# A change to a kernel

A Trainium2 kernel in Tile for eight cores. Each change is traced through the code before it is run; then its result is given, and at the end why.

## The inputs

From the reference program:

~~~python
D_MODEL = 1024
BATCH = 1
SEQ = 2048
DEPTH = 1
PLE_DIM = 256
MIX_WIDTH = D_MODEL
HEAD_DIM = 64
ATT_WIDTH = MIX_WIDTH // 2
N_ATT_HEADS = ATT_WIDTH // HEAD_DIM
SG_WIDTH = MIX_WIDTH - ATT_WIDTH
N_SG_GROUPS = 8
SG_GROUP_DIM = SG_WIDTH // N_SG_GROUPS
CHUNK = 128
Q_BLOCK = 128
D_FF = 4 * D_MODEL
IN_PROJ_WIDTH = 3 * ATT_WIDTH + N_ATT_HEADS + 2 * SG_WIDTH
EPS = 1e-6
kernel_name = "hybrid_fox_gmlp_sandwich_ple"
_drawn_inputs = setup_float32
def setup_float32(seed: int = 0) -> dict:
    key = jax.random.key(0)
    ks = jax.random.split(key, 24)
    n = jax.random.normal
    f32 = jnp.float32
    def gain(k, shape):
        return 1.0 + 0.05 * n(k, shape, f32)
    x = n(ks[0], (BATCH, SEQ, D_MODEL), f32)
    p = n(ks[1], (DEPTH, BATCH, SEQ, PLE_DIM), f32)
    w_in = n(ks[2], (DEPTH, D_MODEL, IN_PROJ_WIDTH), f32) * D_MODEL ** -0.5
    f_bias = (jnp.linspace(1.0, 5.0, N_ATT_HEADS, dtype=f32)[None, :]
              + 0.1 * n(ks[3], (DEPTH, N_ATT_HEADS), f32))
    sg_ln_g = gain(ks[4], (DEPTH, SG_WIDTH))
    sg_ln_b = 0.02 * n(ks[5], (DEPTH, SG_WIDTH), f32)
    sg_w = n(ks[6], (DEPTH, N_SG_GROUPS, CHUNK, CHUNK), f32) * CHUNK ** -0.5
    sg_b = 1.0 + 0.02 * n(ks[7], (DEPTH, N_SG_GROUPS, CHUNK), f32)
    att_out_g = gain(ks[8], (DEPTH, ATT_WIDTH))
    sg_out_g = gain(ks[9], (DEPTH, SG_WIDTH))
    w_out = n(ks[10], (DEPTH, MIX_WIDTH, D_MODEL), f32) * MIX_WIDTH ** -0.5
    pre_mix_g = gain(ks[11], (DEPTH, D_MODEL))
    post_mix_g = gain(ks[12], (DEPTH, D_MODEL))
    pre_ffn_g = gain(ks[13], (DEPTH, D_MODEL))
    post_ffn_g = gain(ks[14], (DEPTH, D_MODEL))
    w_ff1 = n(ks[15], (DEPTH, D_MODEL, D_FF), f32) * D_MODEL ** -0.5
    w_ff2 = n(ks[16], (DEPTH, D_FF, D_MODEL), f32) * D_FF ** -0.5
    ple_w = n(ks[17], (DEPTH, PLE_DIM, D_MODEL), f32) * PLE_DIM ** -0.5
    ple_gate_w = n(ks[18], (DEPTH, D_MODEL, D_MODEL), f32) * D_MODEL ** -0.5
    ple_gate_b = 0.02 * n(ks[19], (DEPTH, D_MODEL), f32)
    return {"x": x, "p": p, "w_in": w_in, "f_bias": f_bias,
            "sg_ln_g": sg_ln_g, "sg_ln_b": sg_ln_b, "sg_w": sg_w, "sg_b": sg_b,
            "att_out_g": att_out_g, "sg_out_g": sg_out_g, "w_out": w_out,
            "pre_mix_g": pre_mix_g, "post_mix_g": post_mix_g,
            "pre_ffn_g": pre_ffn_g, "post_ffn_g": post_ffn_g,
            "w_ff1": w_ff1, "w_ff2": w_ff2,
            "ple_w": ple_w, "ple_gate_w": ple_gate_w, "ple_gate_b": ple_gate_b}
def setup_float32(seed=0):
    import zlib
    import numpy as np
    out = dict(_drawn_inputs(seed))
    spreads = {}
    factors = {'sg_ln_g': 25.573, 'sg_ln_b': 59.997, 'sg_b': 45.445, 'ple_gate_b': 29.08}
    for name, (base, spread) in spreads.items():
        noise = np.random.default_rng([zlib.crc32(name.encode()), seed]).standard_normal(out[name].shape)
        drawn = base * np.exp(spread * noise) if base else spread * noise
        out[name] = __import__('jax').numpy.asarray(drawn.astype(out[name].dtype))
    for name, factor in factors.items():
        out[name] = (out[name] * factor).astype(out[name].dtype)
    return out
def setup_inputs():
    return {k: jnp.asarray(v).astype(jnp.bfloat16) for k, v in setup_float32(0).items()}
~~~

## The kernel

This version passes the check below.

~~~python
import numpy as np
from concourse import bass, mybir
from concourse.libnrt import PhysicalAddress, get_dma_mask_from_physical, logical_to_physical_core_id
BF = mybir.dt.bfloat16
F32 = mybir.dt.float32
AF = mybir.ActivationFunctionType
ALU = mybir.AluOpType
AX = mybir.AxisListType
GROUP = [list(range(8))]
EPS = 1e-6
NORM_MAX = 192.0
DECAY_HI = 56.0
DECAY_LO = 25.0
def input_shard_spec():
    return {}
def kernel(tc, ins, outs):
    nc = tc.nc
    pool_cm = tc.sbuf_pool(name="sb", bufs=1)
    pool = pool_cm.__enter__()
    psum_cm = tc.psum_pool(name="ps", bufs=1)
    psum = psum_cm.__enter__()
    E = mybir.EngineType
    ms = tc.manual_schedule(engines={E.PE, E.Activation, E.SP, E.DVE, E.Pool})
    def T(name, shape, dt, off, bufs=1):
        return pool.tile(shape, dt, name=name, tag=name, offset=off, bufs=bufs)
    O_WOUT, O_FF1, O_GATE, O_PLEW, O_BC = 0, 16384, 81920, 98304, 102400
    O_MISC, O_X, O_PLEV, O_H, O_A, O_B = 110592, 115200, 119296, 123392, 131584, 172672
    wout = T("wout", [128, 8, 1024], BF, O_WOUT)
    wff1 = T("wff1", [128, 8, 4096], BF, O_FF1)
    plew = T("plew", [128, 2, 1024], BF, O_PLEW)
    pmg = T("pmg", [128, 1024], BF, O_BC)
    pfg = T("pfg", [128, 1024], BF, O_BC + 2048)
    gbb = T("gbb", [128, 1024], BF, O_BC + 4096)
    lng = T("lng", [128, 512], BF, O_BC + 6144)
    lnb = T("lnb", [128, 512], BF, O_BC + 7168)
    mo = [O_MISC]
    def M(name, shape, dt):
        n = int(np.prod(shape[1:])) * (2 if dt == BF else 4)
        n = (n + 31) // 32 * 32
        t = T(name, shape, dt, mo[0])
        mo[0] += n
        assert mo[0] <= O_X, mo[0]
        return t
    ident = M("ident", [128, 128], BF)
    tri = M("tri", [128, 128], F32)
    onesf = M("onesf", [128, 128], F32)
    halff = M("halff", [128, 128], F32)
    cols = M("cols", [128, 32], BF)
    fbias = M("fbias", [128, 8], BF)
    e0 = M("e0", [128, 128], BF)
    st = M("st", [128, 64], F32)
    p_t = M("p_t", [128, 2, 256], BF)
    pT = M("pT", [128, 2, 2, 128], BF)
    x = T("x", [128, 2, 1024], BF, O_X)
    plev = T("plev", [128, 2, 1024], BF, O_PLEV)
    aT = T("aT", [128, 8, 256], BF, O_H)
    qk_send = T("qk_send", [128, 8, 256], BF, O_H + 4096)
    w_in = T("w_in", [128, 8, 2568], BF, O_A)
    G = O_GATE
    vf_send_f = T("vf_send", [128, 8, 68], F32, G)
    vf_send = vf_send_f[:].bitcast(BF)
    u_t = T("u_t", [128, 2, 512], BF, G + 2176)
    vg_t = T("vg_t", [128, 2, 512], BF, G + 4224)
    sgw = T("sgw", [128, 8, 128], BF, G + 6272)
    sgwT = T("sgwT", [128, 8, 128], BF, G + 8320)
    ysg = T("ysg", [128, 2, 512], BF, G + 10368)
    ysT = T("ysT", [128, 4, 256], BF, G + 12416)
    gpre, gffn, sgb, gato, gsgo = (cols[:, 0:8], cols[:, 8:16], cols[:, 16:24], cols[:, 24:28], cols[:, 28:32])
    y_send = [T("y_send0", [128, 8, 64], BF, G + 14464), T("y_send1", [128, 8, 64], BF, G)]
    qk_all = T("qk_all", [128, 8, 256], BF, O_B)
    vf_all_f = T("vf_all", [128, 8, 68], F32, O_B + 4096)
    vf_all = vf_all_f[:].bitcast(BF)
    qk2 = T("qk2", [128, 8, 256], BF, O_B + 6272)
    W = T("W", [128, 16, 16], F32, O_B + 10368)
    y_rcv = [T("y_rcv0", [128, 8, 64], BF, O_B + 11392), T("y_rcv1", [128, 8, 64], BF, O_B + 12416)]
    O_V = O_B + 13440
    vps, vo = [], O_V
    for b in range(16):
        if b == 14:
            vo = O_A + 32768
        vps.append(T("vp%d" % b, [128, b + 1, 65], BF, vo))
        vo += ((b + 1) * 130 + 31) // 32 * 32
    NP = 4
    O_P = O_V + 14016
    O_AS = O_P + 2048 * NP
    aTn = T("aTn", [128, 8, 256], BF, O_P)
    ms.__enter__()
    pid = nc.scalar.partition_id()
    loads = []
    def after(d, other):
        tc.add_manual_dep(d.ins, other.ins.name,
                          mybir.DependencyInfo(mybir.DependencyClass.Sync, mybir.DependencyReason.DATA),
                          reason="pace")
    def load(out, in_, lag=2, hold=None):
        d = nc.sync.dma_start(out=out, in_=in_)
        if len(loads) >= lag:
            after(d, loads[-lag])
        if hold is not None:
            after(d, hold)
        loads.append(d)
        return d
    win_src = ins["w_in"][0].rearrange("(k p) c -> p k c", p=128)
    def load_win(c0, c1, k0=0, k1=8, lag=2):
        load(w_in[:, k0:k1, c0:c1], win_src[:, k0:k1, c0:c1], lag=lag)
    for t in range(2):
        nc.scalar.dma_start(out=x[:, t, :], in_=ins["x"][0, bass.ds(pid * 128 + t * 1024, 128), :])
    rows1 = T("rows1", [8, 128], BF, O_V + 6400)
    rows2 = T("rows2", [24, 128], BF, O_V + 6656)
    nc.sync.dma_start(out=rows1[:], in_=ins["pre_mix_g"][0].rearrange("(k p) -> k p", p=128))
    load_win(1024, 1544, 0, 2)
    nc.sync.dma_start(out=fbias[:], in_=ins["f_bias"][0:1, :].broadcast_to([128, 8]))
    nc.sync.dma_start(out=rows2[0:8, :], in_=ins["pre_ffn_g"][0].rearrange("(k p) -> k p", p=128))
    nc.sync.dma_start(out=rows2[8:16, :], in_=ins["sg_b"][0])
    for k in (2, 4, 6):
        load_win(1024, 1544, k, k + 2, lag=9)
    nc.sync.dma_start(out=rows2[16:20, :], in_=ins["att_out_g"][0].rearrange("(k p) -> k p", p=128))
    nc.sync.dma_start(out=rows2[20:24, :], in_=ins["sg_out_g"][0].rearrange("(k p) -> k p", p=128))
    for c0 in (2056, 1544):
        for k2 in range(2):
            load_win(c0, c0 + 512, 4 * k2, 4 * k2 + 4, lag=3)
    load_win(0, 256, lag=3)
    load_win(512, 768, lag=3)
    nc.sync.dma_start(out=sgw[:], in_=ins["sg_w"][0].rearrange("g t s -> t g s"))
    for tl, nm, n in ((lng, "sg_ln_g", 512), (lnb, "sg_ln_b", 512)):
        nc.sync.dma_start(out=tl[:], in_=ins[nm][0:1, :].broadcast_to([128, n]))
    load_win(256, 512, lag=3)
    load_win(768, 1024, lag=3)
    pid_s = nc.sync.partition_id()
    for t in range(2):
        nc.sync.dma_start(out=p_t[:, t, :], in_=ins["p"][0, 0, bass.ds(pid_s * 128 + t * 1024, 128), :])
    load(plew[:], ins["ple_w"][0].rearrange("(k p) c -> p k c", p=128))
    wout_src = ins["w_out"][0].rearrange("(k p) c -> p k c", p=128)
    for c in (2, 3, 0, 1):
        load(wout[:, 2 * c:2 * c + 2, :], wout_src[:, 2 * c:2 * c + 2, :])
    load(pmg[:], ins["post_mix_g"][0:1, :].broadcast_to([128, 1024]))
    ff1_src = ins["w_ff1"][0].rearrange("(k p) c -> p k c", p=128)
    for c in range(2):
        load(wff1[:, :, c * 256:(c + 1) * 256], ff1_src[:, :, c * 256:(c + 1) * 256])
    nc.gpsimd.memset(ident[:], 0.0)
    nc.gpsimd.affine_select(out=ident[:], in_=ident[:], pattern=[[-1, 128]], compare_op=ALU.not_equal, fill=1.0, base=0, channel_multiplier=1)
    mhalf = st[:, 60:61]
    nc.gpsimd.memset(mhalf, -0.5)
    nc.gpsimd.memset(vf_send, 1.0)
    nc.gpsimd.memset(onesf[:], 1.0)
    def rstd(dst, src):
        nc.gpsimd.tensor_scalar(out=dst, in0=src, scalar1=EPS, scalar2=None, op0=ALU.add)
        nc.gpsimd.tensor_tensor(out=dst, in0=dst, in1=mhalf, op=ALU.pow)
    def sumsq(out, in_, n, acc):
        nc.vector.scalar_tensor_tensor(out=out, in0=in_, scalar=1.0 / n, in1=in_, op0=ALU.mult, op1=ALU.mult, accum_out=acc)
    def psg(name):
        return psum.tile([128, 512], F32, name=name, tag="g", bufs=2)
    def psgb(name, k):
        return psum.tile([128, k, 128], BF, name=name, tag="g", bufs=2)
    def psS(name):
        return psum.tile([128, 2, 512], F32, name=name, tag="S", bufs=2)
    junk0 = T("junk0", [128, 1024], BF, O_V + 4096)
    rx = st[:, 2:4]
    zz = T("zz", [128, 512], BF, O_V + 9216)
    blk = M("blk", [128, 2], BF)
    fg = M("fg", [128, 8], F32)
    fgi = M("fgi", [128, 2], mybir.dt.int32)
    nc.vector.memset(zz[:], 0.0)
    wm = psS("wm")
    def warm(n):
        for i in range(n):
            nc.tensor.matmul(wm[:, 0, :], zz[:, 0:128], zz[:], start=True, stop=True)
    warm(8)
    pr = psum.tile([128, 8], BF, name="pr", tag="acc0", bufs=1)
    nc.tensor.transpose(pr[:], rows1[:], ident[0:8, 0:8])
    nc.vector.tensor_copy(cols[:, 0:8], pr[:])
    for t in range(2):
        nc.scalar.activation(junk0[:], x[:, t, :], AF.Square, scale=1.0 / 32.0, accum_out=st[:, t:t + 1])
        rstd(rx[:, t:t + 1], st[:, t:t + 1])
        for k2 in range(2):
            pt = psgb("pt", 4)
            for k in range(4):
                kk = 4 * k2 + k
                nc.tensor.transpose(pt[:, k, :], x[:, t, kk * 128:(kk + 1) * 128], ident[:])
            nc.vector.tensor_tensor(out=aT[:, 4 * k2:4 * k2 + 4, t * 128:(t + 1) * 128], in0=pt[:],
                                    in1=gpre[:, 4 * k2:4 * k2 + 4].unsqueeze(2).broadcast_to([128, 4, 128]), op=ALU.mult)
            warm(2)
    nc.gpsimd.memset(halff[:], 1.0)
    nc.gpsimd.affine_select(out=halff[:], in_=halff[:], pattern=[[0, 128]], compare_op=ALU.is_ge, fill=0.0, base=31, channel_multiplier=-1)
    nc.gpsimd.affine_select(out=tri[:], in_=onesf[:], pattern=[[1, 128]], compare_op=ALU.is_ge, fill=0.0, base=0, channel_multiplier=-1)
    nc.gpsimd.memset(blk[:], 0.0)
    nc.gpsimd.memset(blk[0:64, 0:1], 1.0)
    nc.gpsimd.memset(blk[64:128, 1:2], 1.0)
    nc.gpsimd.memset(e0[:], 0.0)
    nc.gpsimd.memset(e0[0:1, :], 1.0)
    pf = psum.tile([128, 2, 8], F32, name="pf", tag="acc0", bufs=1)
    fl = st[:, 16:32].rearrange("p (t h) -> p t h", t=2)
    fe = st[:, 32:48].rearrange("p (t h) -> p t h", t=2)
    def v_proj(t):
        pv = psg("pv")
        for k in range(8):
            nc.tensor.matmul(pv[:], aT[:, k, t * 128:(t + 1) * 128], w_in[:, k, 1024:1536], start=k == 0, stop=k == 7)
        return pv
    def v_evict(t, pv):
        nc.vector.tensor_scalar(out=vf_send[:, :, t * 66:t * 66 + 64], in0=pv[:].rearrange("p (h d) -> p h d", h=8),
                                scalar1=rx[:, t:t + 1], scalar2=None, op0=ALU.mult)
    rbc = T("rbc", [128, 256], F32, O_V + 7168)
    prb = psum.tile([128, 256], F32, name="prb", tag="acc1", bufs=1)
    dgs = [T("dg%d" % t, [128, 128], F32, O_V + 8192 + 512 * t) for t in range(2)]
    pv0 = v_proj(0)
    for t in range(2):
        for k in range(8):
            nc.tensor.matmul(pf[:, t, :], aT[:, k, t * 128:(t + 1) * 128], w_in[:, k, 1536:1544], start=k == 0, stop=k == 7)
    pv1 = v_proj(1)
    for t in range(2):
        nc.vector.tensor_scalar(out=dgs[t][:], in0=ident[:], scalar1=rx[:, t:t + 1], scalar2=None, op0=ALU.mult)
    v_evict(0, pv0)
    for t in range(2):
        nc.vector.scalar_tensor_tensor(out=fl[:, t, :], in0=pf[:, t, :], scalar=rx[:, t:t + 1], in1=fbias[:], op0=ALU.mult, op1=ALU.add)
    nc.vector.scalar_tensor_tensor(out=fe, in0=fl, scalar=-1.0, in1=fl, op0=ALU.mult, op1=ALU.max)
    nc.scalar.activation(fe, fe, AF.Exp, scale=-1.0)
    nc.scalar.activation(fe, fe, AF.Ln, bias=1.0)
    v_evict(1, pv1)
    for t in range(2):
        nc.tensor.matmul(prb[:, t * 128:(t + 1) * 128], onesf[:], dgs[t][:], start=True, stop=True)
    nc.vector.tensor_copy(rbc[:], prb[:])
    lfs = vf_send_f[:, :, 66:68]
    nc.vector.scalar_tensor_tensor(out=lfs.rearrange("p h t -> p t h"), in0=fl, scalar=0.0, in1=fe, op0=ALU.min, op1=ALU.subtract)
    with tc.collective(replica_groups=GROUP, shared_outs=[vf_all_f[:]], sems=1, stream="vf") as cc:
        (recv,) = cc.sems
        cc.remote_dma_broadcast_einops(vf_all_f[:], vf_send_f[:], remote_sem=recv, rearrange="R p S t -> S p R t")
        cc.wait_inc(recv, 16, acquire=[vf_all_f[:]])
    for k2 in range(4):
        nc.vector.tensor_tensor(out=aTn[:, 2 * k2:2 * k2 + 2, :], in0=aT[:, 2 * k2:2 * k2 + 2, :], in1=rbc[:].unsqueeze(1).broadcast_to([128, 2, 256]), op=ALU.mult)
    def sg_weights():
        pr2 = psum.tile([128, 24], BF, name="pr2", tag="acc1", bufs=1)
        nc.tensor.transpose(pr2[:], rows2[:], ident[0:24, 0:24])
        nc.vector.tensor_copy(cols[:, 8:32], pr2[:])
        pw = psgb("pw", 8)
        for g in range(8):
            nc.tensor.transpose(pw[:, g, :], sgw[:, g, :], ident[:])
        nc.vector.tensor_copy(sgwT[:], pw[:])
        nc.gpsimd.affine_select(out=sgwT[:], in_=sgwT[:], pattern=[[0, 8], [1, 128]], compare_op=ALU.is_ge, fill=0.0, base=0, channel_multiplier=-1)
    def uv(c, dst, t):
        pu = psg("pu")
        for k in range(8):
            nc.tensor.matmul(pu[:], aT[:, k, t * 128:(t + 1) * 128], w_in[:, k, c:c + 512], start=k == 0, stop=k == 7)
        act = nc.scalar.activation(dst[:, t, :], pu[:], AF.Gelu_apprx_tanh, scale=rx[:, t:t + 1])
        return act
    bsts = [T("bst%d" % t, [128, 8], F32, O_V + 6144 + 64 * t) for t in range(2)]
    def ln_a(t):
        nc.vector.bn_stats(out=bsts[t][:, 0:6], in_=vg_t[:, t, :])
        nc.vector.bn_aggr(out=bsts[t][:, 6:8], in_=bsts[t][:, 0:6])
        rstd(bsts[t][:, 7:8], bsts[t][:, 7:8])
    def ln_b(t):
        bst = bsts[t]
        nc.vector.tensor_scalar(out=vg_t[:, t, :], in0=vg_t[:, t, :], scalar1=bst[:, 6:7], scalar2=bst[:, 7:8], op0=ALU.subtract, op1=ALU.mult)
        nc.vector.tensor_tensor(out=vg_t[:, t, :], in0=vg_t[:, t, :], in1=lng[:], op=ALU.mult)
        nc.vector.tensor_tensor(out=vg_t[:, t, :], in0=vg_t[:, t, :], in1=lnb[:], op=ALU.add)
    def sg_mix(t):
        pm = psg("pm")
        for g in range(8):
            nc.tensor.matmul(pm[:, g * 64:(g + 1) * 64], sgwT[:, g, :], vg_t[:, t, g * 64:(g + 1) * 64], start=True, stop=True)
        ys3 = ysg[:, t, :].rearrange("p (g d) -> p g d", g=8)
        nc.vector.tensor_tensor(out=ys3, in0=pm[:].rearrange("p (g d) -> p g d", g=8), in1=sgb.unsqueeze(2).broadcast_to([128, 8, 64]), op=ALU.add)
        nc.vector.tensor_tensor(out=ysg[:, t, :], in0=ysg[:, t, :], in1=u_t[:, t, :], op=ALU.mult)
    def sg_norm(t):
        if t == 0:
            sumsq(u_t[:, t, :], ysg[:, t, :], 512, st[:, 4 + t:5 + t])
        else:
            nc.scalar.activation(u_t[:, t, :], ysg[:, t, :], AF.Square, scale=float(512 ** -0.5), accum_out=st[:, 4 + t:5 + t])
        rstd(st[:, 6 + t:7 + t], st[:, 4 + t:5 + t])
    def sg_scale(t):
        nc.vector.tensor_scalar(out=ysg[:, t, :], in0=ysg[:, t, :], scalar1=st[:, 6 + t:7 + t], scalar2=None, op0=ALU.mult)
    pys = {}
    def sg_transpose_mm(t):
        pys[t] = psgb("py", 4)
        for k in range(4):
            nc.tensor.transpose(pys[t][:, k, :], ysg[:, t, k * 128:(k + 1) * 128], ident[:])
    def sg_transpose_ev(t):
        nc.vector.tensor_tensor(out=ysT[:, :, t * 128:(t + 1) * 128], in0=pys[t][:], in1=gsgo.unsqueeze(2).broadcast_to([128, 4, 128]), op=ALU.mult)
    def ple_t(t):
        pp = psgb("pp", 2)
        for k in range(2):
            nc.tensor.transpose(pp[:, k, :], p_t[:, t, k * 128:(k + 1) * 128], ident[:])
        nc.vector.tensor_copy(pT[:, t, :, :], pp[:])
    def ple_m(t, big):
        for n in range(2):
            for k in range(2):
                nc.tensor.matmul(big[n], pT[:, t, k, :], plew[:, k, n * 512:(n + 1) * 512], start=k == 0, stop=k == 1)
            nc.scalar.copy(plev[:, t, n * 512:(n + 1) * 512], big[n])
    def qk_proj():
        for mt in range(4):
            for w in range(2):
                pq = psg("pq")
                for k in range(8):
                    nc.tensor.matmul(pq[:, 0:256], w_in[:, k, w * 512 + mt * 128:w * 512 + mt * 128 + 128], aTn[:, k, :], start=k == 0, stop=k == 7)
                for hh in range(2):
                    hs = slice(hh * 64, hh * 64 + 64)
                    eng = nc.vector.tensor_copy if w == 0 and mt != 2 else nc.scalar.copy
                    eng(qk_send[w * 64:w * 64 + 64, mt * 2 + hh, :], pq[hs, 0:256])
            yield mt
    cw = T("cw", [128, 5, 16], F32, O_AS + 1088)
    def cumulative():
        nc.vector.tensor_copy(cw[:, 0, :].rearrange("p (t r) -> p r t", t=2), vf_all_f[:, :, 66:68])
        pc = psum.tile([128, 3, 16], F32, name="pc", tag="acc0", bufs=1)
        for i, m in enumerate((tri, onesf, halff)):
            nc.tensor.matmul(pc[:, i, :], m[:], cw[:, 0, :], start=True, stop=True)
        nc.vector.tensor_copy(cw[:, 2:5, :], pc[:])
        nc.vector.tensor_tensor_scan(out=cw[:, 1, :], data0=cw[:, 3, :], data1=cw[:, 3, :], initial=0.0, op0=ALU.add, op1=ALU.bypass)
        nc.vector.tensor_tensor(out=cw[:, 1, :], in0=cw[:, 1, :], in1=cw[:, 3, :], op=ALU.subtract)
        nc.vector.tensor_tensor(out=cw[:, 2, :], in0=cw[:, 2, :], in1=cw[:, 1, :], op=ALU.add)
        nc.vector.tensor_tensor(out=cw[:, 4, :], in0=cw[:, 4, :], in1=cw[:, 1, :], op=ALU.add)
        nc.vector.tensor_tensor(out=W[:], in0=cw[:, 4, :].unsqueeze(2).broadcast_to([128, 16, 16]), in1=cw[:, 2, :].unsqueeze(1).broadcast_to([128, 16, 16]), op=ALU.subtract)
        nc.vector.tensor_scalar(out=W[:], in0=W[:], scalar1=DECAY_HI, scalar2=None, op0=ALU.min)
        dd, ok = cw[:, 0, :], cw[:, 1, :]
        nc.vector.tensor_tensor(out=dd, in0=cw[:, 2, :], in1=cw[:, 4, :], op=ALU.subtract)
        nc.vector.tensor_scalar(out=ok, in0=dd, scalar1=-DECAY_HI, scalar2=None, op0=ALU.is_ge)
        nc.vector.scalar_tensor_tensor(out=ok, in0=dd, scalar=DECAY_LO, in1=ok, op0=ALU.is_le, op1=ALU.mult)
        nc.vector.tensor_reduce(out=fg[:, 4:6], in_=ok.rearrange("p (t r) -> p t r", t=2), axis=AX.X, op=ALU.min)
    sq = T("sq", [128, 2, 8, 128], BF, O_P)
    sc = fg[:, 0:2]
    def flag_a(t):
        ts = slice(t * 128, (t + 1) * 128)
        if t == 0:
            nc.vector.tensor_tensor(out=sq[:, t, :, :], in0=qk_all[:, :, ts], in1=qk_all[:, :, ts], op=ALU.mult)
        else:
            nc.scalar.activation(sq[:, t, :, :], qk_all[:, :, ts], AF.Square)
    def flag_n(t):
        pn = psum.tile([128, 16], F32, name="pn", tag="acc0", bufs=1) if t == 0 else psg("pn")
        for r in range(8):
            nc.tensor.matmul(pn[:, 2 * r:2 * r + 2], sq[:, t, r, :], blk[:], start=True, stop=True)
        return pn
    def flag_b(t, pn):
        nc.vector.tensor_reduce(out=fg[:, 2:3], in_=pn[:, 0:16], axis=AX.X, op=ALU.max)
        nc.vector.scalar_tensor_tensor(out=fg[:, 3:4], in0=fg[:, 2:3], scalar=NORM_MAX, in1=fg[:, 4 + t:5 + t], op0=ALU.is_le, op1=ALU.mult)
        pk = psum.tile([128, 1], F32, name="pk", tag="acc1", bufs=1) if t == 0 else psg("pk")
        nc.tensor.matmul(pk[:, 0:1], onesf[:], fg[:, 3:4], start=True, stop=True)
        return pk
    def flag_c(t, pk):
        if t == 0:
            nc.vector.tensor_scalar(out=sc[:, 0:1], in0=pk[:, 0:1], scalar1=127.5, scalar2=0.125, op0=ALU.is_ge, op1=ALU.mult)
        else:
            nc.vector.scalar_tensor_tensor(out=sc[:, 1:2], in0=pk[:, 0:1], scalar=127.5, in1=sc[:, 0:1], op0=ALU.is_ge, op1=ALU.mult)
            nc.vector.tensor_scalar(out=fgi[:], in0=sc, scalar1=8.0, scalar2=None, op0=ALU.mult)
    def make_vp(b):
        eng = nc.gpsimd if b >= 5 and b % 2 else nc.vector
        for t in range(2):
            n = min(8, b + 1 - 8 * t)
            if n > 0:
                eng.tensor_tensor(out=vps[b][:, 8 * t:8 * t + n, :], in0=vf_all[:, 0:n, t * 66:t * 66 + 65],
                                  in1=W[:, b, 8 * t:8 * t + n].unsqueeze(2).broadcast_to([128, n, 65]), op=ALU.mult)
    uv(2056, vg_t, 0)
    uv(2056, vg_t, 1)
    ln_a(0)
    uv(1544, u_t, 0)
    sg_weights()
    ln_a(1)
    for mt in qk_proj():
        if mt == 0:
            ln_b(0)
            ln_b(1)
        if mt == 1:
            cumulative()
    with tc.collective(replica_groups=GROUP, shared_outs=[qk_all[:]], sems=1, stream="qk") as cc:
        (recv,) = cc.sems
        cc.remote_dma_broadcast_einops(qk_all[:], qk_send[:], remote_sem=recv, rearrange="R p S t -> S p R t")
        cc.wait_inc(recv, 16, acquire=[qk_all[:]])
    sg_mix(0)
    sg_norm(0)
    hold_qk = uv(1544, u_t, 1)
    nc.scalar.activation(W[:], W[:], AF.Exp)
    ple_t(0)
    ple_t(1)
    sg_mix(1)
    sg_norm(1)
    ple_m(0, [psS("pl")[:, 0, :] for n in range(2)])
    make_vp(0)
    qk_ev = qk_all[:].rearrange("p (r two) t -> p r two t", two=2)
    qk2_ev = qk2[:].rearrange("p (r two) t -> p r two t", two=2)
    qk3 = T("qk3", [128, 4, 128], BF, G + 4224)
    def raw_copies():
        nc.vector.tensor_copy(qk3[64:128, :, :], qk_all[0:64, 0:4, 0:128])
        nc.vector.tensor_copy(qk3[0:64, 0:2, :], qk_ev[64:128, 0:2, 0, 0:128])
    def qk_copies(t):
        ts = slice(t * 128, (t + 1) * 128)
        kw = dict(scalar2=8.0, op0=ALU.mult, op1=ALU.mult)
        hi, lo = sc[64:128, t:t + 1], sc[0:64, t:t + 1]
        nc.vector.tensor_scalar(out=qk2[64:128, :, ts], in0=qk_all[0:64, :, ts], scalar1=lo, **kw)
        nc.vector.tensor_scalar(out=qk2_ev[0:64, :, 0, ts], in0=qk_ev[64:128, :, 0, ts], scalar1=hi, **kw)
        if t == 1:
            nc.vector.tensor_scalar(out=qk2_ev[0:64, :, 1, 0:128], in0=qk_ev[64:128, :, 0, 0:128], scalar1=hi, **kw)
    def warm2(n):
        w2 = psg("w2")
        for i in range(n):
            nc.tensor.matmul(w2[:], ident[:], wout[:, 4 + i % 4, 0:512], start=True, stop=True)
    for c in range(2, 16):
        load(wff1[:, :, c * 256:(c + 1) * 256], ff1_src[:, :, c * 256:(c + 1) * 256], hold=hold_qk if c == 2 else None)
    for tl, nm, n in ((pfg, "post_ffn_g", 1024), (gbb, "ple_gate_b", 1024)):
        load(tl[:], ins[nm][0:1, :].broadcast_to([128, n]))
    groups = {}
    def scores(g, pr_):
        th = g // 2
        kb0 = 2 * pr_
        t, r = kb0 // 8, kb0 % 8
        q0 = 4 * g if kb0 < 4 * g + 2 else 4 * g + 2
        nq = 4 * g + 4 - q0
        rq = q0 % 8
        S = psS("S")
        tsl = slice(t * 128, (t + 1) * 128)
        qsl = slice(th * 128, (th + 1) * 128)
        if g == 0:
            k_even, q_up = qk3[0:64, pr_, :], qk3[64:128, 4 - nq:4, :]
        else:
            k_even, q_up = qk2[0:64, r + (1 if th == 1 and t == 0 else 0), tsl], qk2[64:128, rq:rq + nq, qsl]
        nc.tensor.matmul(S[:, 0, 0:nq * 128], k_even, qk_all[0:64, rq:rq + nq, qsl], start=True, stop=True)
        nc.tensor.matmul(S[:, 1, 0:nq * 128], qk_all[64:128, r + 1, tsl], q_up, start=True, stop=True)
        return g, pr_, S, kb0, q0, nq
    def probs(g, pr_, S, kb0, q0, nq):
        P = T("P", [128, 2, 512], BF, O_P, bufs=NP)
        nc.scalar.activation(P[:, :, 0:nq * 128], S[:, :, 0:nq * 128], AF.Exp, scale=sc[:, 0:1] if g == 0 else 0.125)
        for i in range(2):
            kb = kb0 + i
            if kb >= q0:
                o = (kb - q0) * 128
                nc.gpsimd.affine_select(out=P[:, i, o:o + 128], in_=P[:, i, o:o + 128], pattern=[[1, 128]], compare_op=ALU.is_ge, fill=0.0, base=0, channel_multiplier=-1)
        return g, pr_, P, kb0, q0
    def av(g, pr_, P, kb0, q0):
        if pr_ == 0:
            groups[g] = [psum.tile([128, 512], F32, name="acc%d" % i, tag="acc%d" % i, bufs=1) for i in range(2)]
        acc = groups[g]
        for i in range(2):
            kb = kb0 + i
            for b in range(max(q0, kb), 4 * g + 4):
                o = (b - q0) * 128
                for hf in range(2):
                    ps_ = slice(64 * hf, 64 * hf + 64)
                    nc.tensor.matmul(acc[hf][:, (b - 4 * g) * 65:(b - 4 * g) * 65 + 65], P[ps_, i, o:o + 128], vps[b][ps_, kb, :],
                                     start=(kb == 0 and b == 4 * g), stop=(kb == 4 * g + 3), skip_group_check=True)
        if g < 2 and pr_ != 2 * g + 1:
            nc.tensor.matmul(acc[0][:, 260:512], ident[:], plev[:, 0, 0:252], start=False, stop=True, skip_group_check=True)
        if pr_ == 2 * g + 1:
            asum = T("asum%d" % g, [128, 4, 65], F32, O_AS)
            nc.vector.tensor_copy(asum[:], acc[0][:, 0:260].rearrange("p (b d) -> p b d", b=4))
            nc.vector.tensor_tensor(out=asum[:], in0=asum[:], in1=acc[1][:, 0:260].rearrange("p (b d) -> p b d", b=4), op=ALU.add)
            rec = T("rec%d" % g, [128, 4], F32, O_AS + 1056)
            nc.vector.tensor_scalar(out=rec[:], in0=asum[:, :, 64], scalar1=1e-37, scalar2=None, op0=ALU.max)
            nc.vector.reciprocal(rec[:], rec[:])
            ys = y_send[g // 2]
            nc.vector.tensor_tensor(out=ys[:, (4 * g) % 8:(4 * g) % 8 + 4, :], in0=asum[:, :, 0:64], in1=rec[:].unsqueeze(2).broadcast_to([128, 4, 64]), op=ALU.mult)
    h = T("h", [128, 2, 1024], BF, O_H)
    cT = [T("cT0", [128, 8, 128], BF, O_H + 4096), T("cT1", [128, 8, 128], BF, O_H + 6144)]
    rh2 = st[:, 8:10]
    flags = {}
    def read_flags():
        for th in range(2):
            flags[th] = nc.values_load(fgi[0:1, th:th + 1], min_val=0, max_val=1, skip_runtime_bounds_check_because="a 0/1 flag")
    def exact(th, o_diag, o_tmp):
        nk = 8 * th + 8
        with tc.If(flags[th] < 1):
            sfx = str(th)
            offs = [o_tmp]
            def tmp(name, shape, dt):
                t_ = T(name + sfx, shape, dt, offs[0])
                offs[0] += int(np.prod(shape[1:])) * (2 if dt == BF else 4)
                return t_
            cd = T("cd" + sfx, [128, nk, 128], F32, o_diag)
            strip = tmp("strip", [128, 15, 128], BF)
            mk = tmp("mk", [128, 8, 128], BF)
            px = tmp("px", [128, 512], BF)
            pxT = tmp("pxT", [128, 4, 128], BF)
            qb = tmp("qb", [128, 128], BF)
            ax = tmp("ax", [128, 64], F32)
            mx = tmp("mx", [128, 16], F32)
            nc.vector.tensor_scalar(out=mx[:], in0=cw[:, 2, :], scalar1=-8.0, scalar2=None, op0=ALU.mult)
            nc.vector.tensor_tensor(out=cd[:], in0=ident[:].unsqueeze(1).broadcast_to([128, nk, 128]),
                                    in1=mx[:, 0:nk].unsqueeze(2).broadcast_to([128, nk, 128]), op=ALU.mult)
            nc.vector.memset(strip[:, 0:7, :], 0.0)
            nc.vector.memset(strip[:, 7:15, :], -1.0e30)
            nc.gpsimd.affine_select(out=strip[:, 7, :], in_=strip[:, 7, :], pattern=[[1, 128]], compare_op=ALU.is_gt, fill=0.0, base=0, channel_multiplier=-1)
            with tc.For_i(0, 8) as i:
                nc.vector.tensor_copy(qb[64:128, :], qk_all[0:64, bass.ds(i, 1), th * 128:(th + 1) * 128].rearrange("p a b -> p (a b)"))
                nc.vector.tensor_copy(mk[:], strip[:, bass.ds(7 - i, 8), :])
                def scores(c):
                    ps = psg("sx")
                    kb = 4 * c
                    nc.tensor.matmul(ps[:], qb[64:128, :], qk_all[64:128, kb % 8:kb % 8 + 4, (kb // 8) * 128:(kb // 8 + 1) * 128], start=True, stop=False)
                    if kb >= 8 * th:
                        nc.tensor.matmul(ps[:], ident[:], mk[:, kb - 8 * th:kb - 8 * th + 4, :], start=False, stop=False)
                    nc.tensor.matmul(ps[:], onesf[:], cd[:, kb:kb + 4, :], start=False, stop=True)
                    return ps
                for c in range(nk // 4):
                    nc.vector.tensor_reduce(out=mx[:, c:c + 1], in_=scores(c)[:], axis=AX.X, op=ALU.max)
                nc.vector.tensor_reduce(out=mx[:, 4:5], in_=mx[:, 0:nk // 4], axis=AX.X, op=ALU.max)
                nc.vector.tensor_scalar(out=mx[:, 4:5], in0=mx[:, 4:5], scalar1=-0.125, scalar2=None, op0=ALU.mult)
                for c in range(nk // 4):
                    ps = scores(c)
                    nc.scalar.activation(px[:], ps[:], AF.Exp, scale=0.125, bias=mx[:, 4:5], accum_out=mx[:, 8 + c:9 + c])
                    pt = psgb("ptx", 4)
                    for j in range(4):
                        nc.tensor.transpose(pt[:, j, :], px[:, j * 128:(j + 1) * 128], ident[:])
                    nc.vector.tensor_copy(pxT[:], pt[:])
                    pa = psg("pax")
                    for j in range(4):
                        kb = 4 * c + j
                        nc.tensor.matmul(pa[:, 0:64], pxT[:, j, :], vf_all[:, kb % 8, (kb // 8) * 66:(kb // 8) * 66 + 64], start=j == 0, stop=j == 3)
                    if c == 0:
                        nc.vector.tensor_copy(ax[:], pa[:, 0:64])
                    else:
                        nc.vector.tensor_tensor(out=ax[:], in0=ax[:], in1=pa[:, 0:64], op=ALU.add)
                nc.vector.tensor_reduce(out=mx[:, 5:6], in_=mx[:, 8:8 + nk // 4], axis=AX.X, op=ALU.add)
                nc.vector.reciprocal(mx[:, 5:6], mx[:, 5:6])
                nc.vector.tensor_scalar(out=y_send[th][:, bass.ds(i, 1), :].rearrange("p a b -> p (a b)"), in0=ax[:], scalar1=mx[:, 5:6], scalar2=None, op0=ALU.mult)
    def y_exchange(t):
        with tc.collective(replica_groups=GROUP, shared_outs=[y_rcv[t][:]], sems=1, stream="y%d" % t) as cc:
            (recv,) = cc.sems
            cc.remote_dma_broadcast_einops(y_rcv[t][:], y_send[t][:], remote_sem=recv, rearrange="R p S d -> S p R d")
            cc.wait_inc(recv, 16, acquire=[y_rcv[t][:]])
    class OutProj:
        def __init__(self, t, alloc_po, alloc_t):
            self.t, self.alloc_po, self.alloc_t = t, alloc_po, alloc_t
            sfx = str(t)
            self.tt = T("tt" + sfx, [128, 1024], BF, G + 2176)
            self.jk = T("jk" + sfx, [128, 1024], BF, G + 6272 - 2048 * t)
            self.yn = T("yn" + sfx, [128, 512], BF, G + 10368)
            self.yT = T("yT" + sfx, [128, 4, 128], BF, G + 11392)
            self.s = T("sp" + sfx, [128, 8], F32, O_AS + 1408 + 32 * t)
            self.po = {}
        def pre(self, n, k0=0, k1=4):
            t = self.t
            if k0 == 0:
                self.po[n] = self.alloc_po(n)
            for k in range(k0, k1):
                nc.tensor.matmul(self.po[n], ysT[:, k, t * 128:(t + 1) * 128], wout[:, 4 + k, n * 512:(n + 1) * 512], start=k == 0, stop=False)
        def norm_y(self):
            s = self.s
            yr = y_rcv[self.t][:].rearrange("p r d -> p (r d)")
            sumsq(self.jk[:, 0:512], yr, 512, s[:, 0:1])
            rstd(s[:, 1:2], s[:, 0:1])
        def scale_y(self):
            s = self.s
            yr = y_rcv[self.t][:].rearrange("p r d -> p (r d)")
            nc.vector.tensor_scalar(out=self.yn[:], in0=yr, scalar1=s[:, 1:2], scalar2=None, op0=ALU.mult)
        def trans_y(self):
            py = self.alloc_t(0)
            for k in range(4):
                nc.tensor.transpose(py[:, k, :], self.yn[:, k * 128:(k + 1) * 128], ident[:])
            nc.vector.tensor_tensor(out=self.yT[:], in0=py[:], in1=gato.unsqueeze(2).broadcast_to([128, 4, 128]), op=ALU.mult)
        def post(self, n, k0=0, k1=4):
            for k in range(k0, k1):
                nc.tensor.matmul(self.po[n], self.yT[:, k, :], wout[:, k, n * 512:(n + 1) * 512], start=False, stop=k == 3)
            if k1 < 4:
                return
            nc.scalar.activation(self.jk[:, n * 512:(n + 1) * 512], self.po[n], AF.Square, scale=1.0 / 32.0, accum_out=self.s[:, 2 + n:3 + n])
        def resid(self):
            s, t = self.s, self.t
            nc.vector.tensor_tensor(out=s[:, 4:5], in0=s[:, 2:3], in1=s[:, 3:4], op=ALU.add)
            rstd(s[:, 4:5], s[:, 4:5])
            for n in range(2):
                sl = slice(n * 512, (n + 1) * 512)
                nc.vector.scalar_tensor_tensor(out=self.tt[:, sl], in0=self.po[n], scalar=s[:, 4:5], in1=pmg[:, sl], op0=ALU.mult, op1=ALU.mult)
                nc.vector.tensor_tensor(out=h[:, t, sl], in0=self.tt[:, sl], in1=x[:, t, sl], op=ALU.add)
        def trans_h(self, n):
            pt = self.alloc_t(n)
            for k in range(4):
                nc.tensor.transpose(pt[:, k, :], h[:, self.t, n * 512 + k * 128:n * 512 + (k + 1) * 128], ident[:])
            nc.vector.tensor_tensor(out=cT[self.t][:, 4 * n:4 * n + 4, :], in0=pt[:], in1=gffn[:, 4 * n:4 * n + 4].unsqueeze(2).broadcast_to([128, 4, 128]), op=ALU.mult)
        def scale_h(self):
            s, r = self.s, rh2[:, self.t:self.t + 1]
            nc.scalar.activation(self.jk[:], h[:, self.t, :], AF.Square, scale=1.0 / 32.0, accum_out=s[:, 5:6])
            nc.vector.tensor_scalar(out=r, in0=s[:, 5:6], scalar1=EPS, scalar2=None, op0=ALU.add)
            nc.vector.tensor_tensor(out=rm2[:, self.t:self.t + 1], in0=r, in1=r, op=ALU.mult)
            nc.vector.reciprocal(r, r)
            nc.vector.tensor_scalar(out=rsc[:, self.t:self.t + 1], in0=r, scalar1=1.0 / 32.0, scalar2=None, op0=ALU.mult)
    rsc = st[:, 10:12]
    rm2 = st[:, 12:14]
    def acc_t(name, i):
        return psum.tile([128, 4, 128], BF, name=name, tag="acc%d" % i, bufs=1)
    wff2a = T("wff2a", [128, 16, 1024], BF, O_A)
    ff2_src = ins["w_ff2"][0].rearrange("(k p) c -> p k c", p=128)
    for c in range(8):
        load(wff2a[:, 2 * c:2 * c + 2, :], ff2_src[:, 2 * c:2 * c + 2, :])
    pairs = [(g, i) for g in range(4) for i in range(2 * g + 2)]
    prev = None
    op0 = OutProj(0, lambda n: psg("po")[:], lambda n: psgb("pt", 4))
    VF = lambda b: (lambda: make_vp(b))
    fl1 = []
    after_s = {
        0: [VF(4)],
        1: [VF(9), VF(6), lambda: fl1.append(flag_n(1))],
        2: [lambda: fl1.append(flag_b(1, fl1[0])), lambda: sg_transpose_ev(0), VF(8), lambda: flag_c(1, fl1[1])],
        3: [lambda: qk_copies(1), lambda: sg_transpose_mm(1)],
        4: [VF(11), lambda: sg_transpose_ev(1), VF(10)],
        6: [read_flags],
        7: [VF(13)],
        8: [lambda: exact(0, O_H, G + 2176), lambda: y_exchange(0), lambda: op0.pre(0), VF(12), VF(15)],
        9: [VF(14)],
        10: [op0.norm_y],
        11: [op0.scale_y],
        12: [op0.trans_y],
        13: [lambda: op0.post(0)],
        14: [lambda: op0.pre(1)],
        15: [lambda: op0.post(1)],
        16: [op0.resid],
    }
    avs = {2: [0], 3: [1], 5: [2, 3], 6: [4], 7: [5], 9: [6, 7], 10: [8], 11: [9], 12: [10], 13: [11], 15: [12, 13],
           16: [14], 17: [15], 18: [16], 19: [17], 20: [18], 21: [19]}
    flag_a(0)
    flag_a(1)
    warm2(5)
    pn0 = flag_n(0)
    raw_copies()
    sg_scale(0)
    first = [scores(*pairs[n]) for n in range(2)]
    pk0 = flag_b(0, pn0)
    make_vp(1)
    sg_transpose_mm(0)
    flag_c(0, pk0)
    qk_copies(0)
    sg_scale(1)
    make_vp(5)
    make_vp(7)
    make_vp(2)
    make_vp(3)
    done = []
    for n in range(22):
        if n < 20:
            done.append(probs(*(first[n] if n < 2 else scores(*pairs[n]))))
        for f in after_s.get(n, ()):
            f()
        for m in avs.get(n, ()):
            av(*done[m])
    op0.trans_h(0)
    op0.trans_h(1)
    exact(1, O_P, O_V)
    y_exchange(1)
    op1 = OutProj(1, lambda n: psS("po1")[:, 0, :], lambda n: acc_t("pt1", n))
    op1.pre(0)
    op1.pre(1)
    hT = [T("hT0", [128, 32, 128], BF, O_A + 32768), T("hT1", [128, 32, 128], BF, O_WOUT)]
    def ff1(t):
        for f4 in range(8):
            pf1 = psg("pf1")
            for f in range(4):
                for k in range(8):
                    c = (f4 * 4 + f) * 128
                    nc.tensor.matmul(pf1[:, f * 128:(f + 1) * 128], wff1[:, k, c:c + 128], cT[t][:, k, :], start=k == 0, stop=k == 7)
            rl = T("rl%d" % t, [128, 512], BF, O_B + 33024 + 2048 * t, bufs=2)
            nc.scalar.activation(rl[:], pf1[:], AF.Relu)
            nc.vector.tensor_tensor(out=hT[t][:, f4 * 4:f4 * 4 + 4, :].rearrange("p a b -> p (a b)"), in0=rl[:], in1=rl[:], op=ALU.mult)
            yield f4
    for i in ff1(0):
        if i == 2:
            op1.norm_y()
            op1.scale_y()
            op0.scale_h()
        if i == 3:
            op1.trans_y()
        if i == 4:
            op1.post(0)
            op1.post(1)
            op1.resid()
        if i == 6:
            op1.trans_h(0)
            op1.trans_h(1)
            op1.scale_h()
    for _ in ff1(1):
        pass
    wff2b = T("wff2b", [128, 16, 1024], BF, O_B)
    for c in range(8):
        load(wff2b[:, 2 * c:2 * c + 2, :], ff2_src[:, 16 + 2 * c:18 + 2 * c, :])
    gate = T("gate", [128, 8, 1024], BF, O_GATE)
    gate_src = ins["ple_gate_w"][0].rearrange("(k p) c -> p k c", p=128)
    for c in range(4):
        load(gate[:, 2 * c:2 * c + 2, :], gate_src[:, 2 * c:2 * c + 2, :])
    F = O_FF1
    rcv = T("rcv", [128, 2, 8, 1024], BF, F)
    gT = [T("gT0", [128, 8, 128], BF, F + 32768), T("gT1", [128, 8, 128], BF, F + 34816)]
    ob = [T("ob0", [128, 1024], BF, F + 36864), T("ob1", [128, 1024], BF, F + 38912)]
    hbt = [T("hb%d" % t, [128, 1024], BF, F + 41216 + 6144 + 8192 * t) for t in range(2)]
    sfs = [T("sf%d" % t, [128, 8], F32, F + 40960 + 32 * t) for t in range(2)]
    jks = [T("jf%d" % t, [128, 1024], BF, F + 41216 + 8192 * t) for t in range(2)]
    tfs = [T("tf%d" % t, [128, 1024], BF, F + 41216 + 2048 + 8192 * t) for t in range(2)]
    def ff2_mm(t, n, pf2):
        for k in range(32):
            w = wff2a[:, k, n * 512:(n + 1) * 512] if k < 16 else wff2b[:, k - 16, n * 512:(n + 1) * 512]
            nc.tensor.matmul(pf2, hT[t][:, k, :], w, start=k == 0, stop=k == 31)
        s = sfs[t]
        nc.scalar.activation(jks[t][:, n * 512:(n + 1) * 512], pf2, AF.Square, scale=rsc[:, t:t + 1], accum_out=s[:, n:n + 1])
        if n == 0:
            nc.gpsimd.tensor_scalar(out=s[:, 0:1], in0=s[:, 0:1], scalar1=EPS, scalar2=None, op0=ALU.add)
    def ff2_post(t, pf2):
        s, tt, hb = sfs[t], tfs[t], hbt[t]
        nc.gpsimd.tensor_scalar(out=s[:, 2:3], in0=s[:, 1:2], scalar1=s[:, 0:1], scalar2=rm2[:, t:t + 1], op0=ALU.add, op1=ALU.mult)
        nc.gpsimd.tensor_tensor(out=s[:, 2:3], in0=s[:, 2:3], in1=mhalf, op=ALU.pow)
        for n in range(2):
            sl = slice(n * 512, (n + 1) * 512)
            nc.vector.scalar_tensor_tensor(out=tt[:, sl], in0=pf2[n], scalar=s[:, 2:3], in1=pfg[:, sl], op0=ALU.mult, op1=ALU.mult)
            nc.vector.tensor_tensor(out=hb[:, sl], in0=tt[:, sl], in1=h[:, t, sl], op=ALU.add)
    def gate_tr(t, before=None):
        for n in range(2):
            if before:
                before(n)
            pt = acc_t("ptg", n)
            for k in range(4):
                nc.tensor.transpose(pt[:, k, :], hbt[t][:, (4 * n + k) * 128:(4 * n + k + 1) * 128], ident[:])
            nc.scalar.copy(gT[t][:, 4 * n:4 * n + 4, :], pt[:])
    def gate_bias(pg, c0, c1):
        nc.tensor.matmul(pg, e0[:], gbb[:, c0:c1], start=True, stop=False)
    def gate_mm(t, pg, c0, c1):
        for k in range(8):
            nc.tensor.matmul(pg, gT[t][:, k, :], gate[:, k, c0:c1], start=False, stop=k == 7)
    def gate_out(t, pg, c0, c1):
        sg = T("sg%d" % c0, [128, 512], BF, F + 57728 + (c0 // 256) * 1024)[:, 0:c1 - c0]
        nc.scalar.activation(sg, pg, AF.Sigmoid)
        nc.vector.tensor_tensor(out=sg, in0=sg, in1=plev[:, t, c0:c1], op=ALU.mult)
        nc.vector.tensor_tensor(out=ob[t][:, c0:c1], in0=sg, in1=hbt[t][:, c0:c1], op=ALU.add)
    def gather(cc, pieces):
        for arm in tc.SwitchCoreId([E.Pool, E.SP], n=256):
            me = arm.logical % 8
            phys = [logical_to_physical_core_id((arm.logical - me + r) % 128, arm.node_id_4, trn_type="TRN2") for r in range(8)]
            dst = phys[0]
            if me == 0:
                total = sum(bin(get_dma_mask_from_physical(phys[r], dst)).count("1") for r in range(1, 8))
                cc.wait_entry_barrier(synchronizes=[rcv[:, t, :, c0:c1] for _, t, c0, c1 in pieces])
            else:
                pa = PhysicalAddress.from_phys(dst, node_id=arm.node_id_4)
            for sem, t, c0, c1 in pieces:
                src = ob[t][:, c0:c1]
                land = rcv[:, t, :, c0:c1]
                if me == 0:
                    orow = outs[0][0, t * 1024:(t + 1) * 1024, c0:c1].rearrange("(r p) c -> p r c", r=8)
                    nc.sync.dma_start(out=orow[:, 0, :], in_=src)
                    cc.wait_inc(sem, total, acquire=[land])
                    nc.sync.dma_start(out=orow[:, 1:8, :], in_=land[:, 1:8, :])
                else:
                    cc.remote_dma(land[:, me, :], src, remote_sem=sem, pid=pa.pnc, routing_id=pa.rid,
                                  dma_engine_mask=get_dma_mask_from_physical(phys[me], dst))
    with tc.collective(replica_groups=GROUP, shared_outs=[rcv[:]], sems=6, stream="out") as cc:
        pf2_0 = [psum.tile([128, 512], F32, name="pf2", tag="acc%d" % n, bufs=1)[:] for n in range(2)]
        pf2_1 = [psS("pf2")[:, 0, :] for n in range(2)]
        ff2_mm(0, 0, pf2_0[0])
        ff2_mm(0, 1, pf2_0[1])
        ff2_post(0, pf2_0)
        ff2_mm(1, 0, pf2_1[0])
        gate_tr(0)
        for c0, c1 in ((0, 512), (512, 768)):
            pg = psg("pg")[:, 0:c1 - c0]
            gate_bias(pg, c0, c1)
            gate_mm(0, pg, c0, c1)
            gate_out(0, pg, c0, c1)
        gather(cc, [(cc.sems[0], 0, 0, 768)])
        ff2_mm(1, 1, pf2_1[1])
        ff2_post(1, pf2_1)
        pg = psg("pg")[:, 0:256]
        gate_bias(pg, 768, 1024)
        gate_mm(0, pg, 768, 1024)
        ple_m(1, [psum.tile([128, 512], F32, name="pl", tag="acc%d" % n, bufs=1)[:] for n in range(2)])
        gate_out(0, pg, 768, 1024)
        gather(cc, [(cc.sems[1], 0, 768, 1024)])
        pg1 = [(psg("pg") if q < 2 else psS("pg")[:, 0, :])[:, 0:256] for q in range(4)]
        def before(q):
            for i in range(6 - q):
                nc.tensor.matmul(pg1[q], ident[:], gbb[:, 0:256], start=True, stop=True)
            gate_bias(pg1[q], q * 256, q * 256 + 256)
        gate_tr(1, before)
        for q in range(4):
            if q >= 2:
                gate_bias(pg1[q], q * 256, q * 256 + 256)
            gate_mm(1, pg1[q], q * 256, q * 256 + 256)
            gate_out(1, pg1[q], q * 256, q * 256 + 256)
        gather(cc, [(cc.sems[2 + q], 1, q * 256, q * 256 + 256) for q in range(4)])
    ms.__exit__(None, None, None)
    psum_cm.__exit__(None, None, None)
    pool_cm.__exit__(None, None, None)
~~~

## The check

Each version is built for the chip and then run in the instruction-level simulator with its race detector on. The run must end, and the outputs must be finite and agree with the reference within bounds. A version can fail by a data race, a semaphore race, a deadlock, NaN or inf, wrong values, a read of memory that it has not written, or a refusal by the build. The simulator fills memory that was never written with NaN and refuses most reads of bytes that still belong to an earlier tile. Tile gives a tile its slot at its first write; tiles of one tag take their slots in the order in which the code first writes them, while other ready work may be reordered; a deadlock over slots is found when the kernel is built.

## Change 1, to the kernel above

~~~diff
--- before.py
+++ after.py
@@ -580,22 +580,23 @@
     VF = lambda b: (lambda: make_vp(b))
     fl1 = []
     after_s = {
-        0: [VF(4)],
-        1: [VF(9), VF(6), lambda: fl1.append(flag_n(1))],
-        2: [lambda: fl1.append(flag_b(1, fl1[0])), lambda: sg_transpose_ev(0), VF(8), lambda: flag_c(1, fl1[1])],
-        3: [lambda: qk_copies(1), lambda: sg_transpose_mm(1)],
-        4: [VF(11), lambda: sg_transpose_ev(1), VF(10)],
+        0: [lambda: fl1.append(flag_b(1, fl1[0])), VF(4)],
+        1: [VF(9), VF(6), lambda: flag_c(1, fl1[1])],
+        2: [VF(8)],
+        3: [lambda: qk_copies(1)],
+        4: [VF(11), VF(10)],
         6: [read_flags],
         7: [VF(13)],
-        8: [lambda: exact(0, O_H, G + 2176), lambda: y_exchange(0), lambda: op0.pre(0), VF(12), VF(15)],
-        9: [VF(14)],
-        10: [op0.norm_y],
-        11: [op0.scale_y],
-        12: [op0.trans_y],
-        13: [lambda: op0.post(0)],
-        14: [lambda: op0.pre(1)],
-        15: [lambda: op0.post(1)],
-        16: [op0.resid],
+        8: [lambda: exact(0, O_H, G + 1024), lambda: y_exchange(0), VF(12), VF(15)],
+        9: [lambda: sg_scale(1), lambda: sg_transpose_mm(0), lambda: sg_transpose_ev(0)],
+        10: [lambda: sg_transpose_mm(1), lambda: sg_transpose_ev(1)],
+        11: [lambda: op0.pre(0), op0.norm_y],
+        12: [op0.scale_y, VF(14)],
+        13: [op0.trans_y],
+        14: [lambda: op0.post(0)],
+        15: [lambda: op0.pre(1)],
+        16: [lambda: op0.post(1)],
+        17: [op0.resid],
     }
     avs = {2: [0], 3: [1], 5: [2, 3], 6: [4], 7: [5], 9: [6, 7], 10: [8], 11: [9], 12: [10], 13: [11], 15: [12, 13],
            16: [14], 17: [15], 18: [16], 19: [17], 20: [18], 21: [19]}
@@ -608,10 +609,9 @@
     first = [scores(*pairs[n]) for n in range(2)]
     pk0 = flag_b(0, pn0)
     make_vp(1)
-    sg_transpose_mm(0)
+    fl1.append(flag_n(1))
     flag_c(0, pk0)
     qk_copies(0)
-    sg_scale(1)
     make_vp(5)
     make_vp(7)
     make_vp(2)
@@ -644,8 +644,9 @@
             nc.vector.tensor_tensor(out=hT[t][:, f4 * 4:f4 * 4 + 4, :].rearrange("p a b -> p (a b)"), in0=rl[:], in1=rl[:], op=ALU.mult)
             yield f4
     for i in ff1(0):
+        if i == 1:
+            op1.norm_y()
         if i == 2:
-            op1.norm_y()
             op1.scale_y()
             op0.scale_h()
         if i == 3:
~~~

### Trace

1. The hunks, in order.
   - `after_s` 0 to 4: `flag_b(1)` moves from trip 2 to 0 and `flag_c(1)` from 2 to 1. `flag_n(1)` and the four `sg_transpose_*` calls leave. Touches `fg`, `sc`, `fgi` and PSUM tag "g".
   - `after_s` 8 to 17: `exact(0)` scratch base goes from G+2176 to G+1024. `sg_scale(1)`, both transposes and evictions go to 9 and 10. `op0.pre(0)` goes from 8 to 11, the rest of `op0` shifts by one trip, `VF(14)` goes from 9 to 12.
   - Before the loop: `fl1.append(flag_n(1))` replaces `sg_transpose_mm(0)`, and `sg_scale(1)` is removed.
   - `ff1(0)`: `op1.norm_y()` runs at i == 1 instead of 2.

2. Flag chain, names first. `fl1 = []` stands above the dictionary, so the pre-loop append finds it. It makes `fl1[0]` the `pn` tile. Trip 0 evaluates `flag_b(1, fl1[0])` and appends `pk` as `fl1[1]`; trip 1 calls `flag_c(1, fl1[1])`. `flag_c(1)` reads `sc[:, 0:1]`, which `flag_c(0, pk0)` writes before the loop. `fg[:, 2:4]` is rewritten by `flag_b(1)` after the `pk0` matmul has read `fg[:, 3:4]`, an access pair that Tile tracks. `qk_copies(1)` at trip 3 and `read_flags` at trip 6 both come after. The indices are right.

3. Does `flag_n(1)` read `sq` in time? `sq` occupies O_P to O_P+4096, the first two of the four P slots. `flag_a(1)` writes `sq[:, 1]` on ScalarE before `flag_n(0)`, and the read now precedes every `probs` in the code. `P` takes a slot only once `sq` is released, so the move shortens that wait.

4. Could the flags stall PE in a ring? PE order is scores 0, scores 1, `pk0`, the eight `pn` matmuls, then at trip 0 the `pk` matmul. That one waits for VectorE's `flag_b(1)`, which stands behind `flag_c(0)`, `qk_copies(0)` and `make_vp` 2 and 3. Those need `W`, `vf_all`, `qk_all` and `pk0`; none needs a later PE instruction. `scores(*pairs[2])` then needs an S slot freed by `probs` 0, which needs only `sc`. No ring.

5. Tag "g", two slots, in writing order: `w2`, `pn`, `pk`, the tiles inside `exact(0)`, `py` for t=0, `py` for t=1, `po` for n=0, `pt`, `po` for n=1, then `pt` twice in `trans_h`.
   - `pn` is freed by the reduce in `flag_b(1)`, `pk` by `flag_c(1)` at trip 1; both precede `exact(0)`.
   - `py` 0 is evicted at trip 9 and `py` 1 at trip 10, both before `op0.pre(0)` at trip 11.
   - `po` 0 stays held until `resid` at 17. `pt` uses the other slot at 13 and is evicted by the same call; `po` 1 takes that slot at 15.
   - `trans_h` follows the loop, after `resid` has read both `po`.
   At most two are live at once.

6. Scratch of `exact(0)` in bytes. `strip` 15·128·2 = 3840, `mk` 2048, `px` 1024, `pxT` 1024, `qb` 256, `ax` 256, `mx` 64: total 8512. From G+1024 this ends at G+9536. `ysg` spans G+10368 to G+12416 and is now live across this block, because `sg_scale(1)` and the transposes come later. With the old base the end would be G+10688, inside `ysg`; the new base clears it by 832 bytes. `cd0` takes 8·128·4 = 4096 bytes at O_H, exactly `aT`, last read in `uv(1544, u_t, 1)`.

7. What does the lower base newly cover? G+1024 to G+2176, the end of `vf_send`. `y_send[1]` is G to G+1024, so it only touches the scratch at the boundary. `vf_send` is last read by the first collective's broadcast, traced long before; its release orders `strip` after that reader. The other tiles underneath are `u_t`, `vg_t`, `qk3`, `sgw` and `sgwT`. `u_t` ends with the junk output of `sg_norm(1)`; `qk3` is read only by scores of g == 0, pairs 0 and 1; `sgwT` and `vg_t` end in `sg_mix(1)`. All precede trip 8.

8. Does the conditional hide a needed wait? `y_send[1]` overlaps `vf_send` itself and needs its own order whether or not the branch runs. How Tile carries an observed wait out of an untaken `If` is not in the printed lines. The old scratch base already sat on `u_t` and `sgw`, whose bytes later `tt0` and `jk0` reuse, but that does not settle the DMA reader. A small doubt stays here.

9. Late SG work. `sg_scale(1)` reads `st[:, 7:8]` from `sg_norm(1)`; `OutProj` keeps its sums in its own `s` tile, so nothing overwrites that column. `sg_transpose_mm(0)` reads `ysg[:, 0]`, scaled before the loop. `ysT` is complete at trip 10, ahead of `op0.pre(0)` at 11 and `op1.pre` after the loop.

10. `op0.yn` is at G+10368 (1024 bytes) and `yT` at G+11392: together exactly `ysg`. Is `ysg` still needed when they are written? Their tiles are named when `op0` is built, but slots come with the first write: `scale_y` at 12 and `trans_y` at 13. The last `ysg` read is `sg_transpose_mm(1)` at 10. `jk0` at G+6272 is written at 11 over dead `sgw` bytes and exact scratch. Ordered.

11. `VF(14)` at trip 12: g=3 uses `vps[14]`, first in `av(12)` at trip 15. The g=2 consumers need 8 to 11, made by trip 4 and used from trip 9. `vps[4]` to `vps[7]` are made by trip 1, used at trip 5. `vps[12]`, `vps[15]` come at 8 and `vps[13]` at 7. Every read has an earlier write.

12. The exchange. `av(5)` at trip 7 fills the second half of `y_send[0]`; `y_exchange(0)` at 8 follows. `norm_y` at 11 makes VectorE wait for `y_rcv[0]`; every core sends before it waits. `trans_y` on PE at 13 waits for `scale_y`, and `av(11)` comes after it in the same trip. `asum2` then frees `acc0` and `acc1` for `av(12)` at 15. `post(0)` at 14 follows `yT`, `pre(1)` and `post(1)` follow at 15 and 16. No ring.

13. `op1.norm_y()` at i == 1 writes `jk1` at G+4224 to G+5248 and `s1`, then uses Pool for `rstd`. `y_exchange(1)` is already traced. The bytes belonged to `qk3` and the exact scratch, both done; `tt0` ends at G+4224 and `jk0` begins at G+6272. VectorE waiting for the receive only holds `rl` and `hT0` back; the send depends on neither.

14. Weighing: operands, engines and dtypes are those of moved calls, and the arithmetic is unchanged. The riskiest new access is the live `ysg` beside the scratch of `exact(0)`, closed by `exact(0, O_H, G + 1024)` ending at G+9536. The doubt of step 8 is minor. The forecast is a pass.

Verdict before the run: it passes the check (chance of passing: 86 in 100).

### Result

The version passed the check.

## Why change 1 passed

A near version deadlocked:

~~~text
concourse.bass_interp.DeadlockException: Deadlock detected!
Tile mx0_820 (needed by I-812, BassTileConditionalBlock from kernel.py::454) is waiting for a slot of tag 'mx0' (without tag= or offset=, a tile's tag is its name) of pool 'sb' (bufs=1); live tiles on the bytes of that tag's free slots: ysg_130.
If tiles on the same bytes must be live at the same time, give one of them other bytes, for example with offset= or a larger ring window.
Core 0, ins I-890, InstRemoteDMABroadcastHostgenTriggerAnt from kernel.py::509 deadlocked waiting for instruction I-812, BassTileConditionalBlock from kernel.py::454 to start in instruction I-890
[cut]
~~~

From that version to this one:

~~~diff
--- before.py
+++ after.py
@@ -588,5 +588,5 @@
         6: [read_flags],
         7: [VF(13)],
-        8: [lambda: exact(0, O_H, G + 2176), lambda: y_exchange(0), VF(12), VF(15)],
+        8: [lambda: exact(0, O_H, G + 1024), lambda: y_exchange(0), VF(12), VF(15)],
         9: [lambda: sg_scale(1), lambda: sg_transpose_mm(0), lambda: sg_transpose_ev(0)],
         10: [lambda: sg_transpose_mm(1), lambda: sg_transpose_ev(1)],
~~~

The place most likely to break is the scratch of `exact(0)` beside `ysg`. Change 1 postpones `sg_scale(1)` and both `sg_transpose_mm` calls to trips 9 and 10, so `ysg` (G+10368 to G+12416) is still live when the `If` is met at trip 8.

The scratch tiles total 8512 bytes. With `exact(0, O_H, G + 1024)` they end at G+9536, 832 bytes below `ysg`. In the near version, with G+2176, `ax0` lies at G+10368 to G+10624 and `mx0` at G+10624 to G+10688, both inside `ysg`. The message names that overlap: `mx0_820`, needed by the conditional block I-812, waits for bytes on which `ysg_130` is live. The readers that would release `ysg` are written after the `If`, and `manual_schedule` keeps each engine's instructions in written order, so the block cannot start. The broadcast I-890, likely the one of `y_exchange(0)`, waits for I-812.

The rule is in the message and the stated Tile behaviour: a tile gets its slot only when live tiles have left its bytes. In the kernel before change 1 the base G+2176 was safe because `sg_transpose_mm(1)` stood at trip 3.

The newly covered bytes, G+1024 to G+2176, are the upper part of `vf_send`, whose last reader is the first collective's broadcast, written long before.

On a chip. No chip run of this version is shown, and a pass in the simulator leaves that open.

The trace in hindsight. The forecast was right. Step 6 decided it: its 8512, G+10688, G+9536 and 832 recount correctly, and the near version's message confirms the overlap it predicted for the old base.

Step 1 is false in "the four `sg_transpose_*` calls leave" for `after_s` 0 to 4: three stood there, and the fourth, `sg_transpose_mm(0)`, stood before the loop, as its own third bullet says.

Step 3 says too much in "`P` takes a slot only once `sq` is released": by its own bytes `sq` covers two of the four `P` slots, and the printed lines do not show which slot is given first.

Step 4 is false in "which needs only `sc`": `probs` 0 also needs the scores in `S` and a free `P` slot. Even if that slot has to wait for `sq`, PE meets `flag_n(1)` before `scores(*pairs[2])`, so there is still no ring.

Step 13 is false in "only holds `rl` and `hT0` back": the VectorE part of `op0.scale_h()`, written after `norm_y`, is held too.

Step 8 left open how Tile carries a wait out of an untaken `If`. The pass shows no failure from it in this run; it does not show the mechanism.

To carry over. When a tile's last reads are moved past a conditional block that places scratch at fixed offsets, add up the scratch in bytes and check that it overlaps no tile now live across the block.
